# A change to a kernel

A Trainium2 kernel in raw Bass. Each change is traced through the code before it is run; then its result is given, and at the end why.

## The inputs

From the reference program:

~~~python
D_MODEL = 1024
BATCH = 1
SEQ = 512
DEPTH = 2
N_A_LAYERS = DEPTH // 2
N_B_LAYERS = DEPTH - N_A_LAYERS
HEAD_DIM = 64
SB_HEADS = D_MODEL // HEAD_DIM
NSA_HEADS = D_MODEL // HEAD_DIM
NSA_KV_GROUPS = 4
NSA_HPG = NSA_HEADS // NSA_KV_GROUPS
CMP_LEN = 32
CMP_STRIDE = 16
CMP_HIDDEN = 256
SEL_LEN = 64
SEL_TOPK = 16
WINDOW = 512
D_FF = 4 * D_MODEL
ROPE_THETA = 500000.0
ROT_DIM = HEAD_DIM // 4
Q_BLOCK = 128
NORM_EPS = 1e-5
NEG = -1e30
FORCED_SCORE = 1e6
DEPTH_2 = 1
N_META = 16
GRID_W = 64
EPS = 1e-6
A_HEADS = 8
A_HEAD_DIM = 64
A_QK_WIDTH = A_HEADS * 2 * A_HEAD_DIM
A_V_WIDTH = A_HEADS * 2 * A_HEAD_DIM
B_HEADS = 8
B_KV_HEADS = 2
B_GROUP = B_HEADS // B_KV_HEADS
B_HEAD_DIM = 128
B_Q_WIDTH = B_HEADS * B_HEAD_DIM
B_KV_WIDTH = B_KV_HEADS * B_HEAD_DIM
ROPE_THETA_2 = 10000.0
SPLITS = (A_QK_WIDTH, A_QK_WIDTH, A_V_WIDTH, B_Q_WIDTH, B_KV_WIDTH, B_KV_WIDTH, D_MODEL, D_MODEL)
IN_WIDTH = sum(SPLITS)
N_EXPERTS = 16
EXPERT_FF = 512
CAPACITY_FACTOR = 2
def setup_inputs(seed=0):
    out = dict(first_inputs(seed))
    for name, value in second_inputs(seed + 1).items():
        if name != "x":
            out[name + "_2"] = value
    return out
def setup_inputs(seed=0):
    import zlib
    import numpy as np
    out = dict(_drawn_inputs(seed))
    spreads = {}
    factors = {'kv_norm': 8.0,
     'nsa_gate_b': 3.86,
     'g_mix_2': 3.503,
     'lambda_q1_2': 8.0,
     'lambda_k1_2': 3.312,
     'lambda_q2_2': 2.902,
     'g_subln_2': 5.089,
     'g_qnorm_2': 8.0,
     'g_knorm_2': 8.0,
     'g_ffn_2': 3.475}
    for name, (base, spread) in spreads.items():
        noise = np.random.default_rng([zlib.crc32(name.encode()), seed]).standard_normal(out[name].shape)
        drawn = base * np.exp(spread * noise) if base else spread * noise
        out[name] = __import__('jax').numpy.asarray(drawn.astype(out[name].dtype))
    for name, factor in factors.items():
        out[name] = (out[name] * factor).astype(out[name].dtype)
    return out
~~~

## The kernel

This version passes the check below. Parts that the changes do not touch are left out, as marked.

~~~python
from contextlib import ExitStack, contextmanager
import numpy as np
import concourse.bass as bass
from concourse import mybir
F32, BF16, F16, U32 = mybir.dt.float32, mybir.dt.bfloat16, mybir.dt.float16, mybir.dt.uint32
ACT, ALU, AX = mybir.ActivationFunctionType, mybir.AluOpType, mybir.AxisListType
P = 128
D = 1024
KT = D // P
SEQ = 512
QT = SEQ // P
META = 16
# ... lines 13 to 23 left out
CAUSAL = sum(CAUSAL_COLS)
GROUPS = 4
BRANCHES = 3
UNITS = 4 * BRANCHES
CMP_LEN, CMP_STRIDE, CMP_HID = 32, 16, 256
N_CMP = (SEQ - CMP_LEN) // CMP_STRIDE + 1
CMP_KT = CMP_LEN * HD // P
N_GATES = 48
SCORE_AT = [(1, 384), (2, 0), (1, 0), (0, 0)]
PROB_AT = [0, P, 3 * P, 6 * P]
# ... lines 34 to 40 left out
O_TAIL = 128
EXPERTS, CAP, EXPERT_FF = 16, 2 * L2 // 16, 512
# ... lines 43 to 55 left out
def loop(eng, count, **per):
    tallies = per.pop("tallies", [])
    with eng.Fori(0, count) as turn:
        for t, k in tallies:
            t.turn, t.per, t.start = turn, k, t.n
        yield turn
        for t, k in tallies:
            assert t.n - t.start == k, (t.n - t.start, k)
            t.n, t.turn = t.start + k * count, None
class Ring:
# ... lines 66 to 68 left out
    def load(self, sp, name, sources, turns=1):
# ... lines 70 to 73 left out
        for j, s in enumerate(sources):
# ... lines 75 to 78 left out
        def turn_loads(turn):
            for j, s in enumerate(sources):
                if s is None:
                    continue
                slot = (self.at + j) % RING
                sp.wait_ge(self.free, self.at + turn * n + j + 1)
                dst, src = s(self.tile[:, slot, :], turn)
                sp.dma_start(dst, src).then_inc(self.loaded[slot], 16)
# ... lines 87 to 94 left out
    def wait(self, pe, name, j, turn=0):
# ... lines 96 to 98 left out
def cols_tile(w, n_tile):
    def source(slot, turn):
        return (slot.rearrange("p (k n) -> p k n", n=P),
                w[:, bass.ds(n_tile(turn) * P, P)].rearrange("(k p) n -> p k n", p=P))
    return source
def rows_tiles(w, row_tile, col, width=512):
    k = D // width
    def source(slot, turn):
        return (slot.rearrange("p (k n) -> p k n", n=width),
                w[bass.ds(row_tile(turn) * P, k * P), bass.ds(col(turn), width)].rearrange("(k p) n -> p k n", p=P))
    return source
def build_program(nc, A, C, out):
    ctx = ExitStack()
    with ctx:
        def sb(name, shape, dt=F32, stack=ctx):
            return stack.enter_context(nc.sbuf_tensor(name, shape, dt))
# ... lines 115 to 120 left out
        ident_bf = sb("ident_bf", [P, P], BF16)
# ... lines 122 to 129 left out
        bank = [psum[:, k, :] for k in range(8)]
        st = ExitStack()
# ... lines 132 to 143 left out
        st = ExitStack()
# ... lines 145 to 147 left out
        st = ExitStack()
        kv_pairs = sb("kv_pairs", [P, 2, GROUPS, SEQ], stack=st)
        blocks = sb("blocks", [P, 2, CMP_KT, GROUPS * N_CMP], stack=st)
# ... lines 151 to 153 left out
        cmp_x = sb("cmp_x", [P, 2, GROUPS * N_CMP], stack=st)
        cmp_u = sb("cmp_u", [P, 2, GROUPS * N_CMP], stack=st)
        cmp_h = sb("cmp_h", [P, 2, 2, GROUPS * N_CMP], stack=st)
        k_cmp = sb("k_cmp", [P, GROUPS, N_CMP], stack=st)
        v_cmp = sb("v_cmp", [N_CMP, GROUPS, HD], stack=st)
        k_all = sb("k_all", [P, 2, GROUPS, SEQ], stack=st)
        v_all = sb("v_all", [P, 2, QT, GROUPS, HD], stack=st)
        k_grp = sb("k_grp", [P, 2, SEQ], stack=st)
        v_grp = sb("v_grp", [P, 2, QT, HD], stack=st)
        kc_grp = sb("kc_grp", [P, N_CMP], stack=st)
        vc_grp = sb("vc_grp", [N_CMP, HD], stack=st)
        q_raw = sb("q_raw", [P, 2, SEQ], stack=st)
        q_rot = sb("q_rot", [P, 2, SEQ], stack=st)
# ... lines 167 to 170 left out
        rot1 = sb("rot1", [P, P], stack=st)
        probs = sb("probs", [P, 2, CAUSAL], stack=st)
        probs_T = sb("probs_T", [P, 2, CAUSAL], stack=st)
        gate_w = sb("gate_w", [P, KT, N_GATES], stack=st)
        gate_b = sb("gate_b", [P, N_GATES], stack=st)
        gates = sb("gates", [P, QT, N_GATES], stack=st)
        future_neg = sb("future_neg", [P, P], stack=st)
# ... lines 178 to 186 stand in the diff
        sig = sb("sig", [P, 2, L2], stack=st)
        q2 = sb("q2", [P, 2, L2], stack=st)
        k2 = sb("k2", [P, 2, L2], stack=st)
        v2 = sb("v2", [P, 2, T2, P], stack=st)
        prob_a = sb("prob_a", [P, 2, L2], stack=st)
        prob_b = sb("prob_b", [P, 2, L2], stack=st)
        w_T = sb("w_T", [P, 2, T2, P], stack=st)
# ... lines 194 to 214 left out
        st = ExitStack()
# ... lines 216 to 250 left out
        dve_step, act_step = sem("dve_step"), sem("act_step")
# ... lines 252 to 262 left out
        ns_grp, ns_q, ns_qe, ns_s, ns_m, ns_p, ns_f, ns_tt, ns_t, ns_o, ns_oe = (
# ... lines 264 to 269 left out
        gq_b, gq_br, gq_x, gq_sd, gq_s, gq_m, gq_p, gq_f, gq_tt, gq_t, gq_o, gq_oe = (
            sem(f"gq_{s}") for s in ("b", "br", "x", "sd", "s", "m", "p", "f", "tt", "t", "o", "oe"))
# ... lines 272 to 302 left out
        def _(sp):
# ... lines 304 to 306 left out
            for dst, src in ((ident, C["ident"]), (tri_neg, C["tri_neg"]), (past01, C["past01"]), (past_neg, C["past_neg"])):
                sp.dma_start(dst[:, :], src[:, :]).then_inc(const_in, 16)
            for k, g in enumerate((A["norm_gain"][0, 0], A["norm_gain"][0, 1], A["kv_norm"], A["norm_gain"][1, 0],
# ... lines 310 to 322 left out
            for dst, src in ((pos_rows[:, :], A["cmp_pos"].rearrange("c (k l) d -> (c k) (l d)", l=2)),
# ... lines 324 to 328 left out
                sp.dma_start(dst, src).then_inc(nsa_in, 16)
# ... lines 330 to 341 left out
            for dst, src in ((dist[:, :, :], C["dist"]), (cos2[:, :], C["cos2"]), (sin2[:, :], C["sin2"]), (rot2[:, :], C["rot2"]),
# ... lines 343 to 348 left out
                sp.dma_start(dst, src).then_inc(b2_in, 16)
            w = A["w_in_2"][0]
            def head(p):
# ... lines 352 to 365 left out
            for dst, src in ((router_w[:, :, :], A["w_router_2"][0].rearrange("(k p) n -> p k n", p=P)),
                             (slot_no[:, :], C["slot_no"]), (token_no[:, :], C["token_no"])):
                sp.dma_start(dst, src).then_inc(moe_in, 16)
# ... lines 369 to 384 left out
        def norm_act(act, u, eps_rows=None):
# ... lines 386 to 389 left out
            act.sem_inc(norm_sq, 1)
# ... lines 391 to 394 left out
        def norm_dve(dve, u, eps):
            base = norm_base(u)
            dve.wait_ge(norm_sq, u + 1)
            dve.tensor_scalar(rstd[:, :], ssq[:, :], 1.0 / D, eps, ALU.mult, ALU.add).then_inc(norm_ms, 1)
# ... lines 399 to 406 left out
            for t in range(NORM_TILES[u]):
# ... lines 408 to 410 left out
                for c in range(2):
                    dve.wait_ge(norm_tp, 2 * (base + t) + c + 1)
                    src = bank[2 * (t % 2) + c][:, :].rearrange("p (k n) -> p k n", k=4)[:, :, 0:r]
                    dve.tensor_tensor(xT[:, 4 * c:4 * c + 4, t * P:t * P + r], src,
                                      gains[:, GAIN[u], 4 * c:4 * c + 4].unsqueeze(2).broadcast_to([P, 4, r]), ALU.mult).then_inc(norm_ev, 1)
# ... lines 416 to 428 left out
        def plain_norm_dve(dve, u, eps, tiles):
            dve.wait_ge(norm_sq, u + 1)
            dve.tensor_scalar(rstd[:, :], ssq[:, :], 1.0 / D, eps, ALU.mult, ALU.add).then_inc(norm_ms, 1)
# ... lines 432 to 436 left out
        def kv_pe(pe):
            pe.wait_ge(nsa_in, NSA_CONST)
            pe.transpose(bank[7][:, 0:2 * CMP_KT], pos_rows[:, :], ident[0:2 * CMP_KT, 0:2 * CMP_KT]).then_inc(pos_T, 1)
            def tile(n):
# ... lines 441 to 450 left out
                pe.sem_inc(slot_free, 1)
# ... lines 452 to 465 left out
            for c in range(2):
                for k in range(CMP_KT):
# ... lines 468 to 470 left out
                    for e in range(2):
                        last = pe.matmul(bank[4 + 2 * c + e][:, 0:GROUPS * N_CMP], w[:, k % 4, e * P:(e + 1) * P], blocks[:, c, k, :],
                                         start=(k == 0), stop=(k == CMP_KT - 1))
                    if k == CMP_KT - 1:
                        last.then_inc(cmp_mm, 1)
                        pe.wait_ge(cmp_mm, c + 1)
                        pe.sem_inc(slot_free, 1)
# ... lines 478 to 480 left out
            for half in range(2):
                for e in range(2):
                    pe.matmul(bank[0][HD * half:HD * half + HD, 0:GROUPS * N_CMP], cmp_w2[:, 0, e, :], cmp_h[:, 0, e, :],
                              start=(e == 0), stop=(e == 1))
            for g in range(GROUPS):
                for e in range(2):
                    last = pe.matmul(bank[1][0:N_CMP, g * HD:(g + 1) * HD], cmp_h[:, 1, e, g * N_CMP:(g + 1) * N_CMP],
                                     cmp_w2[:, 1, e, :], start=(e == 0), stop=(e == 1))
            last.then_inc(cmp_kv, 1)
        def kv_dve(dve):
            dve.wait_ge(nsa_in, NSA_CONST)
            dve.tensor_copy(future_neg_bf[:, :], future_neg[:, :])
# ... lines 493 to 502 left out
            def take_blocks(c, k0, k1):
                dve.wait_ge(kv_ev, 2 * c + 2)
                for k in range(k0, k1):
                    last = dve.tensor_scalar(blocks[:, c, k, :].rearrange("p (g n) -> p g n", g=GROUPS),
                                             kv_pairs[:, c, :, bass.ds(2 * k, N_CMP, CMP_STRIDE)],
                                             pos_off[:, c * CMP_KT + k:c * CMP_KT + k + 1], None, ALU.add)
                if k1 == CMP_KT:
                    last.then_inc(cmp_blk, 1)
            for br, n0 in ((0, 4), (1, 8)):
# ... lines 512 to 515 left out
                for n in (n0, n0 + 1):
                    raw = (rope_a if n % 2 == 0 else rope_b)
                    dve.wait_ge(kv_rot, KV_ROT[n] + 1)
                    dve_t.inc(dve.tensor_tensor(q_raw[:, 0, :], raw[:, :], cos1[:, :], ALU.mult))
                    step(dve, dve.tensor_tensor(q_raw[:, 1, :], bank[4 + n % 2][:, :], sin1[:, :], ALU.mult))
                    for gi in range(2):
                        r = slice(HD * gi, HD * gi + HD)
                        for half in range(2):
                            last = dve.tensor_tensor(k_all[HD * half:HD * half + HD, br, 2 * (n - n0) + gi, :],
                                                     q_raw[r, 0, :], q_raw[r, 1, :], ALU.add)
# ... lines 526 to 528 left out
                    dve.tensor_copy(v_all[:, br, :, 2 * (n - n0):2 * (n - n0) + 2, :],
                                    bank[(n + 2) % 4][:, :].rearrange("p (t g d) -> p t g d", t=QT, g=2)).then_inc(kv_ev, 1)
                take_blocks(br, 0, CMP_KT)
            for c in range(2):
                dve.wait_ge(cmp_mm, c + 1)
                for e in range(2):
                    last = dve.tensor_copy(cmp_x[:, e, :], bank[4 + 2 * c + e][:, 0:GROUPS * N_CMP])
                step(dve, last)
                step(dve, dve.tensor_tensor(cmp_u[:, :, :], cmp_x[:, :, :], cmp_x[:, :, :], ALU.mult))
                step(dve, dve.tensor_scalar(cmp_u[:, :, :], cmp_u[:, :, :], GELU_C, 1.0, ALU.mult, ALU.add))
                dve.tensor_tensor(cmp_u[:, :, :], cmp_u[:, :, :], cmp_x[:, :, :], ALU.mult).then_inc(cmp_uu, 1)
                dve.wait_ge(cmp_ee, c + 1)
                step(dve, dve.tensor_scalar(cmp_u[:, :, :], cmp_u[:, :, :], 0.5, 0.5, ALU.mult, ALU.add))
# ... lines 542 to 544 left out
            dve.tensor_copy(k_cmp[:, :, :].rearrange("p g n -> p (g n)"), bank[0][:, 0:GROUPS * N_CMP])
            dve.tensor_copy(v_cmp[:, :, :].rearrange("p g d -> p (g d)"), bank[1][0:N_CMP, 0:GROUPS * HD]).then_inc(cmp_out, 1)
# ... lines 547 to 556 left out
        def gates_dve(dve):
            dve.wait_ge(gate_mm, 1)
            dve.tensor_tensor(gates[:, :, :], bank[4][:, 0:QT * N_GATES].rearrange("p (t n) -> p t n", t=QT),
                              gate_b[:, :].unsqueeze(1).broadcast_to([P, QT, N_GATES]), ALU.add).then_inc(gate_x, 1)
            dve.wait_ge(gate_in, 1)
        def gates_act(act):
            act.wait_ge(gate_x, 1)
            act.activation(gates[:, :, :], gates[:, :, :], ACT.Sigmoid).then_inc(gate_in, 1)
# ... lines 565 to 570 stand in the diff
            b, at = SCORE_AT[i]
            return bank[b][:, at:at + P * (i + 1)]
        def nsa_pe(pe, g):
            def project(u):
                slot = ring.wait(pe, "nsa", 4 * u, g)
                mm_T(pe, bank[7 - u][:, :], slot, xT[:, :, 0:SEQ]).then_inc(ns_q, 1)
                pe.wait_ge(ns_q, g * 4 + u + 1)
                pe.sem_inc(slot_free, 4)
            def rotate(u):
                pe.wait_ge(ns_qe, g * 4 + u + 1)
                pe.matmul(bank[7 - u][:, :], rot1[:, :], q_raw[:, u, :], start=True, stop=True).then_inc(ns_q, 1)
            def scores(n):
# ... lines 583 to 601 stand in the diff
                pe.wait_ge(ns_t, g * UNITS + n + 1)
                if br == 0:
                    for i in range(QT):
                        last = pe.transpose(bank[3][0:N_CMP, i * P:(i + 1) * P], probs[:, n % 2, i * N_CMP:(i + 1) * N_CMP], ident[:, :])
                else:
                    for j in range(QT):
                        b, at, _ = PT_AT[j]
                        for i in range(j, QT):
                            last = pe.transpose(bank[b][:, at + (i - j) * P:at + (i - j + 1) * P],
                                                probs[:, n % 2, PROB_AT[i] + j * P:PROB_AT[i] + (j + 1) * P], ident[:, :])
                last.then_inc(ns_tt, 1)
            def weigh(n):
                u, r, br = unit(n)
                pe.wait_ge(ns_t, g * UNITS + n + 2)
                if br == 0:
                    pe.wait_ge(ns_oe, g * 4 + n // BRANCHES + 1)
                    pe.matmul(bank[6][0:HD, :], vc_grp[:, :], probs_T[0:N_CMP, n % 2, 0:SEQ], start=True, stop=False, skip_group_check=True)
                    return
                for j in range(QT):
                    at = PT_AT[j][2]
                    last = pe.matmul(bank[6][0:HD, j * P:SEQ], v_grp[:, br - 1, j, :], probs_T[:, n % 2, at:at + CAUSAL_COLS[j]],
                                     start=False, stop=(br == 2 and j == QT - 1), skip_group_check=True)
                if br == 2:
# ... lines 625 to 631 left out
            for n in range(UNITS):
                if n + 1 < UNITS:
                    scores(n + 1)
                if n:
                    weigh(n - 1)
                transposes(n)
            weigh(UNITS - 1)
# ... lines 639 to 652 stand in the diff
                if br == 0:
                    act.activation(probs_T[0:N_CMP, n % 2, 0:SEQ], bank[3][0:N_CMP, :], ACT.Copy).then_inc(ns_t, 1)
                    return
                act.activation(probs_T[:, n % 2, 0:SEQ], bank[3][:, :], ACT.Copy)
                act.activation(probs_T[:, n % 2, SEQ:2 * SEQ], bank[4][:, :], ACT.Copy)
                act.activation(probs_T[:, n % 2, 2 * SEQ:CAUSAL], bank[5][:, 0:256], ACT.Copy).then_inc(ns_t, 1)
            exps(0)
            for n in range(UNITS):
                if n + 1 < UNITS:
                    exps(n + 1)
                take(n)
        def nsa_dve(dve, g):
            def one(ap):
                return ap.rearrange("p a n -> p (a n)")
            for br in range(2):
                dve.tensor_copy(k_grp[:, br, :], one(k_all[:, br, bass.ds(g, 1), :]))
                dve.tensor_copy(v_grp[:, br, :, :], v_all[:, br, :, bass.ds(g, 1), :].rearrange("p t a d -> p t (a d)"))
            dve.tensor_copy(kc_grp[:, :], one(k_cmp[:, bass.ds(g, 1), :]))
            dve.tensor_copy(vc_grp[:, :], one(v_cmp[:, bass.ds(g, 1), :])).then_inc(ns_grp, 1)
            for u in range(2):
                dve.wait_ge(ns_q, g * 4 + u + 1)
                dve.tensor_scalar(q_raw[:, u, :], bank[7 - u][:, :], HD ** -0.5, None, ALU.mult).then_inc(ns_qe, 1)
            for u in range(2):
                dve.wait_ge(ns_q, g * 4 + 3 + u)
                dve_t.inc(dve.tensor_tensor(rope_a[:, :], q_raw[:, u, :], cos1[:, :], ALU.mult))
# ... lines 678 to 710 stand in the diff
            nsa_out(dve, g, 3)
        def nsa_out(dve, g, head):
            dve.wait_ge(ns_o, g * 4 + head + 1)
            r = slice(HD * (head % 2), HD * (head % 2) + HD)
            dve.tensor_copy(oT[r, bass.ds(g * 2 + head // 2, 1), 0:SEQ].rearrange("p a n -> p (a n)"), bank[6][0:HD, :]).then_inc(ns_oe, 1)
        def two(b, r=P):
            return psum[0:r, b:b + 2, 0:CH2]
        def halves(ap):
            return ap.rearrange("p (c n) -> p c n", c=2)
        def half(c):
            return slice(c * CH2, (c + 1) * CH2)
        def project2(pe, name, j, turn, made, taken, no):
            slot = ring.wait(pe, name, j, turn)
            for c in range(2):
                pe.wait_ge(taken, no + c + 1)
                mm_T(pe, bank[7][:, 0:CH2], slot, xT[:, :, half(c)]).then_inc(made, 1)
                if c:
                    pe.wait_ge(made, no + 2)
                    pe.sem_inc(slot_free, 1)
                yield
        def project_v2(pe, name, j, turn, made, taken, no, slots):
# ... lines 732 to 740 left out
            pe.sem_inc(slot_free, slots)
            yield
        def take2(dve, dst, c, taken):
            dve.tensor_copy(dst[:, half(c)], bank[7][:, 0:CH2]).then_inc(taken, 1)
# ... lines 745 to 756 left out
        def weigh2(pe, n, t, u):
            r = rows_of(t)
            dst = bank[6][:, t * P:(t + 1) * P] if t < QT else bank[5][:, O_TAIL:O_TAIL + META]
            for j in range(T2):
                k = rows_of(j)
                last = pe.matmul(dst, v2[0:k, u, j, :], w_T[0:k, n % 2, j, 0:r], start=(j == 0), stop=(j == T2 - 1))
# ... lines 763 to 767 left out
        def df_pe_head(pe, hd, u, parts):
            parts = iter(parts)
            def scores(t):
# ... lines 771 to 775 left out
                for m in range(2):
                    f = slice(HD * m, HD * m + HD)
                    for c in range(2):
                        dst, k = bank[2 * m + c][0:r, 0:CH2], slice(c * CH2, (c + 1) * CH2)
                        last = pe.matmul(dst, q2[f, u, t * P:t * P + r], k2[f, u, k], start=True, stop=(t == QT), skip_group_check=True)
                        if t < QT:
                            last = pe.matmul(dst, slope[:, u, :], dist[:, t, k], start=False, stop=True, skip_group_check=True)
# ... lines 783 to 811 left out
        def df_act_head(act, hd):
            def exps(t):
                r = rows_of(t)
                act.wait_ge(df_m, hd * T2 + t + 1)
                for m, dst in enumerate((prob_a, prob_b)):
                    last = act.activation(halves(dst[0:r, t % 2, :]), two(2 * m, r), ACT.Exp, bias=top2[0:r, m:m + 1],
                                          scale=HD ** -0.5, accum_out=rsum2[0:r, m:m + 1])
# ... lines 819 to 830 left out
        def df_dve_head(dve, hd, u, take):
            def maxima(t):
                r = rows_of(t)
                dve.wait_ge(df_s, hd * T2 + t + 1)
                for m in range(2):
                    last = dve.reduce_max(top2[0:r, m:m + 1], two(2 * m, r), AX.XY)
                step(dve, last)
                dve.tensor_scalar(top2[0:r, :], top2[0:r, :], -HD ** -0.5, None, ALU.mult).then_inc(df_m, 1)
            maxima(0)
            for t in range(T2):
# ... lines 841 to 846 left out
                dve.scalar_tensor_tensor(a, b, rinv2[0:r, 1:2], a, ALU.mult, ALU.add).then_inc(df_f, 1)
# ... lines 848 to 855 left out
            dve.tensor_scalar(halves(var2[:, :]), two(0), EPS2, None, ALU.add).then_inc(df_v, 1)
# ... lines 857 to 862 left out
        def ready2_dve(dve):
# ... lines 864 to 878 left out
            dve.tensor_scalar(neg_lam[:, :], neg_lam[:, :], -LAM_INIT, None, ALU.add).then_inc(b2_ready, 1)
# ... lines 880 to 886 left out
        def branch_pe(pe, b):
            with loop(pe, 2) as turn:
                for n in range(4):
                    i = turn * 4 + (b * KT + n)
                    for m, src in enumerate((xT, oT)):
                        slot = ring.wait(pe, f"br{b}", 2 * n + m, turn)
# ... lines 893 to 898 left out
                        pe.sem_inc(slot_free, 1)
# ... lines 900 to 906 left out
        def branch_dve(dve, b, per):
            with loop(dve, 2, tallies=[(dve_t, per)]) as turn:
                for n in range(4):
# ... lines 910 to 915 left out
                    else:
                        gated = sig[:, n % 2, :]
                        step(dve, dve.tensor_tensor(halves(gated), halves(gated), two(4 * (n % 2) + 2), ALU.mult))
                        dve.tensor_tensor(m, m, gated, ALU.add).then_inc(br_m, 1)
# ... lines 920 to 924 left out
        def gq_pe_turn(pe, kv):
# ... lines 926 to 987 left out
            pe.sem_inc(slot_free, 2)
        def gq_act_turn(act, kv):
# ... lines 990 to 992 left out
            def exps(n):
                r = rows_of(n % T2)
                act.wait_ge(gq_m, kv * UN + n + 1)
                act.activation(halves(prob_a[0:r, n % 2, :]), two(2 * (n % 2), r), ACT.Exp, bias=top2[0:r, n % 2:n % 2 + 1],
                               scale=P ** -0.5, accum_out=rsum2[0:r, n % 2:n % 2 + 1]).then_inc(gq_p, 1)
# ... lines 998 to 1008 left out
        def gq_dve_turn(dve, kv):
            def piece(tile, what, c):
                dve.wait_ge(gq_b, kv * USES + use_no(tile, what) + c + 1)
# ... lines 1012 to 1019 left out
            def variance(tile, c):
                piece(tile, "mean", c)
                dve.tensor_scalar(var2[:, half(c)], bank[7][:, 0:CH2], EPS2, None, ALU.add).then_inc(gq_br, 1)
# ... lines 1023 to 1029 left out
            def rotated(tile, c):
# ... lines 1031 to 1033 left out
                dve.wait_ge(dve_step, dve_t.value())
                dst = k2[:, 0, half(c)] if tile == 0 else q2[:, (tile - 1) % 2, half(c)]
# ... lines 1036 to 1050 left out
            def maxima(n):
                r, c = rows_of(n % T2), n % 2
                dve.wait_ge(gq_s, kv * UN + n + 1)
                step(dve, dve.reduce_max(top2[0:r, c:c + 1], two(2 * c, r), AX.XY))
                dve.tensor_scalar(top2[0:r, c:c + 1], top2[0:r, c:c + 1], -P ** -0.5, None, ALU.mult).then_inc(gq_m, 1)
# ... lines 1056 to 1081 left out
        def route_pe(pe):
# ... lines 1083 to 1090 left out
            for t in range(T2):
                r = rows_of(t)
                dst = bank[1][0:EXPERTS, t * P:(t + 1) * P] if t < QT else bank[2][0:EXPERTS, 0:META]
# ... lines 1094 to 1108 left out
        def route_act(act):
            act.wait_ge(rt_x, 1)
            act.activation(logits[:, :, :], logits[:, :, :], ACT.Exp).then_inc(rt_e, 1)
        def route_dve(dve):
# ... lines 1113 to 1123 left out
            dve.tensor_tensor(logits[:, :, :], logits[:, :, :], wide(lmax[:, :]), ALU.subtract).then_inc(rt_x, 1)
# ... lines 1125 to 1149 left out
            dve.tensor_scalar(work[:, :], work[:, :], -1.0, None, ALU.add).then_inc(rt_s, 1)
# ... lines 1151 to 1153 left out
            for e in range(EXPERTS):
                if e >= 2:
                    dve.wait_ge(rt_pk, e - 1)
                dve.tensor_tensor(one_hot[:, e % 2, :, :], slot_no[:, :].unsqueeze(1).broadcast_to([P, T2, CAP]),
                                  slot_T[:, :, e:e + 1].broadcast_to([P, T2, CAP]), ALU.is_equal).then_inc(rt_oh, 1)
# ... lines 1159 to 1169 left out
        def ex_up_pe(pe, name, j, turn, i, u):
# ... lines 1171 to 1187 left out
            pe.sem_inc(slot_free, 1)
        def ex_down_pe(pe, name, j, turn, i, u):
# ... lines 1190 to 1205 left out
            pe.sem_inc(slot_free, 1)
# ... lines 1207 to 1230 left out
        def ex_put(pool, i, u):
# ... lines 1232 to 1235 left out
            pool.indirect_dma_start(y_dram[:, :], bass.IndirectOffsetOnAxis(ap=no_put[:, u, :], axis=0), ys[:, u, :], None,
                                    compute_op=ALU.add).then_inc(ex_out, 16)
            pool.wait_ge(ex_out, e * 16 + 16)
            pool.sem_inc(ex_done, 1)
        def ex_get(pool, i, u):
# ... lines 1241 to 1244 left out
            pool.indirect_dma_start(xs[:, u, :], None, u_dram[:, :], bass.IndirectOffsetOnAxis(ap=no_get[:, u, :], axis=0)).then_inc(ex_x[u], 16)
        def mm_T(pe, dst, slot, src, k0=0, k1=KT):
# ... lines 1247 to 1250 left out
        def mm_N(pe, dst, slot, t, r=P):
# ... lines 1252 to 1255 left out
        def sb_project(pe, name, j, turn, p):
            slot = None
            for n, b in ((0, 5), (1, 6)):
                for half in range(2):
# ... lines 1260 to 1263 left out
                    if half:
                        last.then_inc(sb_pj, 1)
                        pe.wait_ge(sb_pj, p * 3 + n + 1)
                        pe.sem_inc(slot_free, 1)
# ... lines 1268 to 1270 left out
            for half in range(2):
                for t in (2 * half, 2 * half + 1):
                    last = mm_N(pe, bank[7][:, t * P:(t + 1) * P], slot, t)
                if half:
                    last.then_inc(sb_pj, 1)
                    pe.wait_ge(sb_pj, p * 3 + 3)
                    pe.sem_inc(slot_free, 2)
                yield
        def sb_pair_pe(pe, p, u, project):
# ... lines 1280 to 1284 left out
            for hh in range(2):
# ... lines 1286 to 1292 left out
                for i in range(QT):
                    n = CAUSAL_COLS[i]
                    for j in range(i, QT):
                        pe.matmul(bank[i][:, n - CAUSAL_COLS[j]:n], (tri_neg if j == i else ones_neg)[:, :],
                                  softp[:, CAUSAL_AT[j]:CAUSAL_AT[j] + CAUSAL_COLS[j]], start=False, stop=False,
                                  skip_group_check=True)
                    pe.matmul(bank[i][:, 0:P], ident_bf[:, :], past_neg_bf[:, :], start=False, stop=True,
                              skip_group_check=True).then_inc(sb_zi, 1)
# ... lines 1301 to 1308 left out
        def w_out_pe(pe):
            for n in range(2):
                for k in range(KT):
# ... lines 1312 to 1319 left out
                    if k == KT - 1:
                        pe.wait_ge(acc_done, 6 * UPD + (n + 1) * T2)
                        pe.sem_inc(slot_free, 1)
                    elif k % 2:
                        last.then_inc(slot_free, 1)
        def accumulate_N(pe, name, lhs, kts, tiles, n_base, bank_wait, turn=0, j0=0, per=0):
            for n in range(2):
                for j in range(kts // 2):
                    w = ring.wait(pe, name, j0 + n * (kts // 2) + j, turn).rearrange("p (k n) -> p k n", n=512)
                    for kk in range(2):
                        k = 2 * j + kk
                        for t in range(tiles):
# ... lines 1332 to 1335 left out
                    if k == kts - 1:
                        pe.wait_ge(acc_done, turn * per + n_base + (n + 1) * tiles)
                        pe.sem_inc(slot_free, 1)
                    else:
                        last.then_inc(slot_free, 1)
        def ff_pe(pe, m, upd):
            with loop(pe, 2) as f:
                for j in range(FF_HALF):
# ... lines 1344 to 1350 left out
                    pe.sem_inc(slot_free, 1)
# ... lines 1352 to 1354 left out
        def _(pe):
            pe.sem_inc(slot_free, RING)
            pe.sem_inc(ex_xt, 2)
# ... lines 1358 to 1363 left out
            with loop(pe, PAIRS // 2 - 1) as turn:
# ... lines 1365 to 1377 left out
            with loop(pe, GROUPS) as g:
                nsa_pe(pe, g)
            pe.wait_ge(ns_oe, 4 * GROUPS + 1)
# ... lines 1381 to 1389 left out
            with loop(pe, HEADS2 // 2 - 1) as turn:
# ... lines 1391 to 1397 left out
            with loop(pe, KV2) as kv:
# ... lines 1399 to 1406 left out
            with loop(pe, EXPERTS // 2 - 1) as turn:
# ... lines 1408 to 1414 left out
        def sb_pair_act(act, p):
            for hh in range(2):
# ... lines 1417 to 1421 left out
                act_t.inc(act.activation(absz[:, :], absz[:, :], ACT.Exp, scale=-1.0))
                act.wait_ge(act_step, act_t.value())
                act.activation(absz[:, :], absz[:, :], ACT.Ln, bias=1.0).then_inc(sb_l, 1)
                for i in range(QT):
                    act.wait_ge(sb_zi, hd * QT + i + 1)
                    act.activation(stick[:, CAUSAL_AT[i]:CAUSAL_AT[i] + CAUSAL_COLS[i]], bank[i][:, 0:CAUSAL_COLS[i]], ACT.Exp).then_inc(sb_a, 1)
        def ff_act(act, m):
            with loop(act, 2) as f:
                for j in range(FF_HALF):
                    n = f * FF_HALF + (m * 2 * FF_HALF + j)
                    act.wait_ge(ff_mm, n + 1)
                    act.wait_ge(ff_hid, n + 1)
                    act.activation(relu[:, j % 2, :], bank[j % 4][:, :], ACT.Relu).then_inc(ff_relu, 1)
        act_t, dve_t = Tally(act_step), Tally(dve_step)
# ... lines 1436 to 1442 stand in the diff
            act.sem_inc(gq_p, 2)
            act.sem_inc(gq_t, 1)
            act.sem_inc(ex_xe, 1)
            act.wait_ge(const_in, ALL_CONST)
            act.wait_ge(gains_in, 1)
            norm_act(act, 0)
            with loop(act, PAIRS // 2 - 1, tallies=[(act_t, 4 * (QT + 1))]) as turn:
# ... lines 1450 to 1461 left out
            with loop(act, GROUPS) as g:
# ... lines 1463 to 1469 left out
            act.activation(lam[:, :], lam[:, :], ACT.Exp).then_inc(lam_e, 1)
# ... lines 1471 to 1473 left out
            with loop(act, HEADS2) as hd:
                df_act_head(act, hd)
            branch_act(act, 0)
            with loop(act, KV2) as kv:
# ... lines 1478 to 1483 left out
            with loop(act, EXPERTS // 2 - 1) as turn:
# ... lines 1485 to 1489 left out
        def step(dve, ins):
            dve_t.inc(ins)
            dve.wait_ge(dve_step, dve_t.value())
# ... lines 1493 to 1500 left out
        def sb_pair_dve(dve, p, u, take):
            for hh in range(2):
                hd = p * 2 + hh
                dve.wait_ge(sb_l, hd + 1)
                for i in range(QT):
                    s = slice(CAUSAL_AT[i], CAUSAL_AT[i] + CAUSAL_COLS[i])
                    dve_t.inc(dve.scalar_tensor_tensor(softp[:, s], bank[i][:, 0:CAUSAL_COLS[i]], 0.0, absz[:, s], ALU.max, ALU.add))
                dve.wait_ge(dve_step, dve_t.value())
# ... lines 1509 to 1519 left out
                dve.tensor_copy(oT[HD * hh:HD * hh + HD, bass.ds(p, 1), 0:SEQ].rearrange("p a n -> p (a n)"),
                                bank[4][0:HD, :]).then_inc(sb_oe, 1)
        def w_out_dve(dve):
            for n in range(2):
                for t in range(T2):
# ... lines 1525 to 1527 left out
                    dve.tensor_tensor(hs, bank[(n * T2 + t) % 8][0:r, :], hs, ALU.add).then_inc(h_upd, 1)
        def residual_dve(dve, done):
            for n in range(2):
                for t in range(QT):
                    dve.wait_ge(acc_done, done + n * QT + t + 1)
                    hs = h[:, t, 512 * n:512 * n + 512]
                    dve.tensor_tensor(hs, bank[4 * (1 - n) + t][:, :], hs, ALU.add).then_inc(h_upd, 1)
        def ff_dve(dve, m, upd):
            with loop(dve, 2) as f:
# ... lines 1537 to 1542 left out
        def _(dve):
            dve.sem_inc(sb_pe, 3)
            dve.sem_inc(sb_oe, 1)
            dve.sem_inc(ff_hid, 2)
            dve.sem_inc(ns_oe, 1)
            dve.sem_inc(df_pe, 1)
            dve.sem_inc(df_v, 1)
            dve.sem_inc(df_oe, 1)
            dve.sem_inc(br_m, 2)
            dve.sem_inc(gq_br, 1)
            dve.sem_inc(gq_oe, 1)
            dve.sem_inc(ex_h, 1)
            dve.sem_inc(ex_he, 1)
            dve.sem_inc(ex_ye, 1)
            dve.sem_inc(ex_done, 2)
            dve_t.inc(dve.memset(ssq[:, :], 0.0))
            dve.memset(ones_neg[:, :], -1.0)
            dve.wait_ge(const_in, ALL_CONST)
            dve.tensor_copy(ident_bf[:, :], ident[:, :])
# ... lines 1562 to 1567 left out
            with loop(dve, PAIRS // 2 - 1, tallies=[(dve_t, 4 * QT)]) as turn:
                sb_pair_dve(dve, turn * 2, 0, True)
                sb_pair_dve(dve, turn * 2 + 1, 1, True)
            sb_pair_dve(dve, PAIRS - 2, 0, True)
            sb_pair_dve(dve, PAIRS - 1, 1, False)
            residual_dve(dve, 0)
            norm_dve(dve, 1, EPS1)
            ff_dve(dve, 0, UPD)
            norm_dve(dve, 2, EPS1)
# ... lines 1577 to 1583 stand in the diff
            ff_dve(dve, 1, 4 * UPD)
            dve.wait_ge(gain_in, 16)
            plain_norm_dve(dve, 5, EPS1, QT)
            ready2_dve(dve)
            norm_dve(dve, 6, EPS2)
            for n in range(6):
                df_take(dve, n, 0, 0)
            with loop(dve, HEADS2 // 2 - 1, tallies=[(dve_t, 2 * (4 * T2 + 2))]) as turn:
# ... lines 1592 to 1596 left out
            with loop(dve, KV2, tallies=[(dve_t, 50)]) as kv:
# ... lines 1598 to 1604 left out
            with loop(dve, EXPERTS // 2 - 1, tallies=[(dve_t, 4)]) as turn:
# ... lines 1606 to 1615 left out
        def _(pool):
# ... lines 1617 to 1629 left out
            with loop(pool, EXPERTS // 2 - 1) as turn:
# ... lines 1631 to 1666 left out
def constants():
# ... lines 1668 to 1670 left out
    cmp_ok = (CMP_STRIDE * np.arange(N_CMP) + CMP_LEN - 1)[None, None, :] <= tok[:, :, None]
    cos1, sin1, rot1 = rope_tables_1()
    cos2, sin2, rot2 = rope_tables_2()
    return {
# ... lines 1675 to 1678 left out
        "cmp_neg": np.where(cmp_ok, f(0), f(-1e30)).astype(f),
        "cmp_any": cmp_ok.any(-1).astype(f),
# ... lines 1681 to 1699 left out
~~~

## The check

Each version is built for the chip and then run in the instruction-level simulator with its race detector on. The run must end, and the outputs must be finite and agree with the reference within bounds. A version can fail by a data race, a semaphore race, a deadlock, NaN or inf, wrong values, a read of memory that it has not written, or a refusal by the build. The simulator fills memory that was never written with NaN and refuses most reads of bytes that still belong to an earlier tile.

## Change 1, to the kernel above

~~~diff
--- before.py
+++ after.py
@@ -178,9 +178,9 @@
         future_neg_bf = sb("future_neg_bf", [P, P], BF16, stack=st)
         cmp_neg = sb("cmp_neg", [P, QT, N_CMP], stack=st)
         cmp_any = sb("cmp_any", [P, QT], stack=st)
-        top = sb("top", [P, QT], stack=st)
-        rsum = sb("rsum", [P, QT], stack=st)
-        factor = sb("factor", [P, QT], stack=st)
+        top = sb("top", [P, 2, QT], stack=st)
+        rsum = sb("rsum", [P, 2, QT], stack=st)
+        factor = sb("factor", [P, 2, QT], stack=st)
         st.close()
         st = ExitStack()
         merged = sb("merged", [P, KT, L2], stack=st)
@@ -565,6 +565,17 @@
         def unit(n):
             head, br = n // BRANCHES, n % BRANCHES
             return head // 2, slice(HD * (head % 2), HD * (head % 2) + HD), br
+        PIECES = ((3,), (2, 0), (1,))
+        PER_HEAD = 1 + 2 * len(PIECES)
+        def piece(n, k):
+            head, br = n // BRANCHES, n % BRANCHES
+            return head * PER_HEAD + (3 * br - 2 + k if br else 0)
+        def piece_before(n, k):
+            head, br = n // BRANCHES, n % BRANCHES
+            return piece(n, 0) + (-1, (-4, -3, -1)[k], k - 3)[br]
+        PER_GROUP = 4 * PER_HEAD
+        def pieces(br):
+            return PIECES if br else (range(QT),)
         def score_bank(i, br):
             if br == 0:
                 return bank[2][:, 256 + 32 * i:256 + 32 * i + N_CMP]
@@ -583,19 +594,19 @@
                 u, r, br = unit(n)
                 if n == 0:
                     pe.wait_ge(ns_grp, g + 1)
-                pe.wait_ge(ns_p, g * UNITS + n + 1)
-                for i in (3, 2, 0, 1) if br else range(QT):
-                    q = slice(i * P, (i + 1) * P)
-                    if br == 0:
-                        last = pe.matmul(score_bank(i, 0), q_raw[r, u, q], kc_grp[r, :], start=True, stop=True)
-                        continue
-                    if n < 2 or n == 7:
-                        pe.wait_ge(ns_qe, g * 4 + 3 + u)
-                    dst = score_bank(i, br)
-                    pe.matmul(dst, q_rot[r, u, q], k_grp[r, br - 1, 0:P * (i + 1)], start=True, stop=False, skip_group_check=True)
-                    last = pe.matmul(dst[:, i * P:(i + 1) * P], ident_bf[:, :], future_neg_bf[:, :], start=False, stop=True,
-                                     skip_group_check=True)
-                last.then_inc(ns_s, 1)
+                if n in (1, 7):
+                    pe.wait_ge(ns_qe, g * 4 + 3 + u)
+                for k, tiles in enumerate(pieces(br)):
+                    pe.wait_ge(ns_p, g * PER_GROUP + piece_before(n, k) + 4)
+                    for i in tiles:
+                        q, dst = slice(i * P, (i + 1) * P), score_bank(i, br)
+                        if br == 0:
+                            last = pe.matmul(dst, q_raw[r, u, q], kc_grp[r, :], start=True, stop=True)
+                            continue
+                        pe.matmul(dst, q_rot[r, u, q], k_grp[r, br - 1, 0:P * (i + 1)], start=True, stop=False, skip_group_check=True)
+                        last = pe.matmul(dst[:, i * P:(i + 1) * P], ident_bf[:, :], future_neg_bf[:, :], start=False, stop=True,
+                                         skip_group_check=True)
+                    last.then_inc(ns_s, 1)
             def transposes(n):
                 _, _, br = unit(n)
                 pe.wait_ge(ns_f, g * UNITS + n + 1)
@@ -639,14 +650,15 @@
         def nsa_act(act, g):
             def exps(n):
                 _, _, br = unit(n)
-                act.wait_ge(ns_m, g * UNITS + n + 1)
-                if br == 0:
-                    act.activation(probs[:, n % 2, 0:QT * N_CMP], probs[:, n % 2, 0:QT * N_CMP], ACT.Exp).then_inc(ns_p, 1)
-                    return
-                for i in range(QT):
-                    last = act.activation(probs[:, n % 2, PROB_AT[i]:PROB_AT[i] + P * (i + 1)], score_bank(i, br), ACT.Exp,
-                                          bias=top[:, i:i + 1], accum_out=rsum[:, i:i + 1])
-                last.then_inc(ns_p, 1)
+                for k, tiles in enumerate(pieces(br)):
+                    act.wait_ge(ns_m, g * PER_GROUP + piece(n, k) + 1)
+                    if br == 0:
+                        act.activation(probs[:, n % 2, 0:QT * N_CMP], probs[:, n % 2, 0:QT * N_CMP], ACT.Exp).then_inc(ns_p, 1)
+                        return
+                    for i in tiles:
+                        last = act.activation(probs[:, n % 2, PROB_AT[i]:PROB_AT[i] + P * (i + 1)], score_bank(i, br), ACT.Exp,
+                                              bias=top[:, n % 2, i:i + 1], accum_out=rsum[:, n % 2, i:i + 1])
+                    last.then_inc(ns_p, 1)
             def take(n):
                 _, _, br = unit(n)
                 act.wait_ge(ns_tt, g * UNITS + n + 1)
@@ -678,33 +690,41 @@
                 step(dve, dve.tensor_tensor(rope_b[:, :], bank[7 - u][:, :], sin1[:, :], ALU.mult))
                 dve.tensor_tensor(q_rot[:, u, :], rope_a[:, :], rope_b[:, :], ALU.add).then_inc(ns_qe, 1)
                 dve.wait_ge(ns_qe, g * 4 + 3 + u)
+            def cmp_probs(n):
+                return probs[:, n % 2, 0:QT * N_CMP].rearrange("p (t n) -> p t n", t=QT)
+            def maxima(n):
+                br, p = n % BRANCHES, cmp_probs(n)
+                for k, tiles in enumerate(pieces(br)):
+                    dve.wait_ge(ns_s, g * PER_GROUP + piece(n, k) + 1)
+                    if br == 0:
+                        s = bank[2][:, 256:384].rearrange("p (t n) -> p t n", t=QT)[:, :, 0:N_CMP]
+                        step(dve, dve.tensor_tensor(p, s, cmp_neg[:, :, :], ALU.add))
+                        step(dve, dve.reduce_max(top[:, n % 2, :], p, AX.X))
+                        dve.tensor_tensor(p, p, top[:, n % 2, :].unsqueeze(2).broadcast_to([P, QT, N_CMP]), ALU.subtract).then_inc(ns_m, 1)
+                        return
+                    for i in tiles:
+                        last = dve.reduce_max(top[:, n % 2, i:i + 1], score_bank(i, br), AX.X, negate=True)
+                    last.then_inc(ns_m, 1)
+            maxima(0)
             for n in range(UNITS):
                 head, br = n // BRANCHES, n % BRANCHES
-                p = probs[:, n % 2, 0:QT * N_CMP].rearrange("p (t n) -> p t n", t=QT)
-                dve.wait_ge(ns_s, g * UNITS + n + 1)
+                p = cmp_probs(n)
+                if n + 1 < UNITS:
+                    maxima(n + 1)
+                dve.wait_ge(ns_p, g * PER_GROUP + piece(n, len(pieces(br)) - 1) + 4)
+                sums = rsum[:, n % 2, :]
                 if br == 0:
-                    s = bank[2][:, 256:384].rearrange("p (t n) -> p t n", t=QT)[:, :, 0:N_CMP]
-                    step(dve, dve.tensor_tensor(p, s, cmp_neg[:, :, :], ALU.add))
-                    step(dve, dve.reduce_max(top[:, :], p, AX.X))
-                    dve.tensor_tensor(p, p, top[:, :].unsqueeze(2).broadcast_to([P, QT, N_CMP]), ALU.subtract).then_inc(ns_m, 1)
-                else:
-                    for i in range(QT):
-                        last = dve.reduce_max(top[:, i:i + 1], score_bank(i, br), AX.X)
-                    step(dve, last)
-                    dve.tensor_scalar(top[:, :], top[:, :], -1.0, None, ALU.mult).then_inc(ns_m, 1)
-                dve.wait_ge(ns_p, g * UNITS + n + 2)
+                    step(dve, dve.reduce_sum(sums, p, AX.X))
+                step(dve, dve.reciprocal(factor[:, n % 2, :], sums))
+                gate = gates[:, :, bass.ds(g * 4 + (br * 16 + head), 1)].rearrange("p t a -> p (t a)")
+                step(dve, dve.tensor_tensor(factor[:, n % 2, :], factor[:, n % 2, :], gate, ALU.mult))
                 if br == 0:
-                    step(dve, dve.reduce_sum(rsum[:, :], p, AX.X))
-                step(dve, dve.reciprocal(factor[:, :], rsum[:, :]))
-                gate = gates[:, :, bass.ds(g * 4 + (br * 16 + head), 1)].rearrange("p t a -> p (t a)")
-                step(dve, dve.tensor_tensor(factor[:, :], factor[:, :], gate, ALU.mult))
-                if br == 0:
-                    step(dve, dve.tensor_tensor(factor[:, :], factor[:, :], cmp_any[:, :], ALU.mult))
-                    dve.tensor_tensor(p, p, factor[:, :].unsqueeze(2).broadcast_to([P, QT, N_CMP]), ALU.mult).then_inc(ns_f, 1)
+                    step(dve, dve.tensor_tensor(factor[:, n % 2, :], factor[:, n % 2, :], cmp_any[:, :], ALU.mult))
+                    dve.tensor_tensor(p, p, factor[:, n % 2, :].unsqueeze(2).broadcast_to([P, QT, N_CMP]), ALU.mult).then_inc(ns_f, 1)
                 else:
                     for i in range(QT):
                         rows = probs[:, n % 2, PROB_AT[i]:PROB_AT[i] + P * (i + 1)]
-                        last = dve.tensor_scalar(rows, rows, factor[:, i:i + 1], None, ALU.mult)
+                        last = dve.tensor_scalar(rows, rows, factor[:, n % 2, i:i + 1], None, ALU.mult)
                     last.then_inc(ns_f, 1)
                 if br == 0 and head:
                     nsa_out(dve, g, head - 1)
@@ -1436,7 +1456,7 @@
         @block.scalar
         def _(act):
             act.sem_inc(ff_relu, 4)
-            act.sem_inc(ns_p, 1)
+            act.sem_inc(ns_p, 3)
             act.sem_inc(ns_t, 1)
             act.sem_inc(df_p, 1)
             act.sem_inc(df_t, 1)
@@ -1577,7 +1597,7 @@
             kv_dve(dve)
             norm_dve(dve, 3, EPS1)
             gates_dve(dve)
-            with loop(dve, GROUPS, tallies=[(dve_t, 52)]) as g:
+            with loop(dve, GROUPS, tallies=[(dve_t, 44)]) as g:
                 nsa_dve(dve, g)
             residual_dve(dve, 3 * UPD)
             norm_dve(dve, 4, EPS1)
~~~

### Trace

1. The diff in order.
 - `top`, `rsum`, `factor` grow from `[P, QT]` to `[P, 2, QT]`, 48 more bytes per partition in all.
 - New helpers `PIECES`, `piece`, `piece_before`, `pieces`, and `PER_GROUP` = 4 * 7 = 28.
 - `scores`: waits on `ns_p` and increments `ns_s` per piece (banks 0, 1, 2); the `ns_qe` wait moves ahead of the loop.
 - `exps`: waits on `ns_m` and increments `ns_p` per piece; `top` and `rsum` are indexed by `n % 2`.
 - `nsa_dve`: new `maxima(n)` runs one unit ahead, uses `reduce_max(..., negate=True)`, and drops the separate multiply by -1.
 - Initial `ns_p` goes from 1 to 3; the `dve_t` tally from 52 to 44.

2. Is piece numbering consistent with banks? `SCORE_AT = [(1, 384), (2, 0), (1, 0), (0, 0)]` puts tile 3 in bank 0, tiles 2 and 0 in bank 1, tile 1 in bank 2 columns 0..255. The br 0 scores use bank 2 from column 256. `PIECES = ((3,), (2, 0), (1,))` is therefore one bank per piece. Indices within head h: br 0 at 7h, br 1 at 7h+1..3, br 2 at 7h+4..6. Head 3 ends at 27, so 28 per group agrees.

3. Does `piece_before` name the last user of the same bank? For br 0: 7h-1, the previous br 2 piece 2, bank 2. For br 1: 7h+1-4 = 7(h-1)+4 (bank 0), 7h+1-3 = 7(h-1)+5 (bank 1), 7h+1-1 = 7h (the br 0 scores, bank 2). For br 2: 7h+4+k-3 = 7h+1+k, br 1 piece k. All match. With 3 initial counts, piece m finished means `ns_p` = m+4, which is the wait's value.
 First trips, g=0: n=0 waits for 3; n=1 waits for 1, 2, 4. Middle, n=5 (head 1, br 2): 8+4, 9+4, 10+4. Last, n=11: 22+4, 23+4, 24+4. For g=1, n=0 waits for 28-1+4 = 31, which is all 28 pieces plus 3. Only the scalar engine increments it, in order.

4. Can a bank be touched by two engines at once? Per bank the chain is matmul, `ns_s`, vector read, `ns_m`, scalar Exp, `ns_p`, next matmul. In piece (2, 0) both reductions precede the single `ns_m`, and both Exps precede `ns_p`, so bank 1 is never read by both engines. For br 0 the bank-2 read is the `tensor_tensor` adding `cmp_neg`, followed by `step`; `ns_p` comes after it through `ns_m`. The Trainium skill's PSUM page says that two engines on one bank and quadrant collide even at different columns; separation by bank, not address, is what this numbering gives. Overlap exists only between different banks.

5. Do the start flags spoil an open sum? In bank 1 tile 2 is started, its diagonal block added and stopped before tile 0's `start=True` clears the bank's bits. Data survive such a clear and tile 2 needs no more adds. In bank 2 the br 0 scores have been consumed before tile 1 starts. Closed.

6. Does `maxima(n + 1)` overwrite probabilities still being read? For br 0 at n+1=3 it writes `probs` slot 1, last used by unit 1. It waits for `ns_s` of unit 3. The tensor engine issues scores(3) in turn 2, after transposes(1) of turn 1, and the skill's tensor engine page states that matmuls complete in program order. Transposes(1) in turn waited for `ns_f` of unit 1, so the factor multiplies are also past. For br 1 and 2 the scalar Exp writes the slot after `ns_m`, which follows the same `ns_s`.

7. Are the doubled statistics safe? `top[:, (n+1)%2]` was read by exps(n-1), or by the vector engine's own subtraction if unit n-1 is br 0; the vector engine waited for that unit's last `ns_p` in turn n-1, before `maxima(n + 1)` in turn n. `rsum` slot (n+1)%2 was read by the reciprocal of turn n-1 under `step`, before `ns_m` of unit n+1 is sent. `factor` slot n%2 was last read in turn n-2 and every later write follows many `step` waits. Across groups 12 is even, so slots keep alternating. The final wait of turn n, `piece(n, len(...)-1) + 4`, covers all accumulator writes: for n=1 it is 3+4 = 7, initial 3 plus four pieces. Each of the four `rsum` columns is written, since the pieces together hold tiles 3, 2, 0, 1.

8. Does dropping a `step` leave a stale read on the vector engine? The old `step(dve, last)` guarded the read by the -1 multiply, which is gone. The remaining consumer is the scalar engine's `bias=top[...]`, behind `ns_m` on the piece's last reduction. The br 0 reduction to subtraction still has `step`. `reduce_max` with `negate=True` reads one PSUM input and writes fp32 SBUF, legal for the engine. The Trainium skill does not say whether the builder takes that keyword; it appears nowhere else in the printed lines, so a small doubt stays.

9. Is the tally right? Rope gives 2 * 2 = 4. Each br 0 unit: add, max, sum, reciprocal, gate, `cmp_any` = 6, times 4 = 24. Each other unit: reciprocal, gate = 2, times 8 = 16. Total 44. The same counting on the old code gives 4 + 24 + 24 = 52.

10. Can the new lookahead deadlock? Vector turn n first needs scores(n+1). The tensor engine issues these at the start of turn n, after transposes(n-1), which need `ns_f(n-1)` from vector turn n-1. scores(n+1) need at most the Exps of unit n, whose `ns_m` came from `maxima(n)` in turn n-1; the scalar queue runs exps(n) before take(n-1). At head changes, turn 3: `nsa_out(0)` waits for weigh(2), issued after scores(4), needing take(2), which the scalar queue places after exps(3); `maxima(3)` has already fed it. weigh(3) waits for `ns_oe` in turn 4, after nsa_out(0). At n=11 no lookahead is made, and nsa_out(3) follows. No cycle.

11. Is `q_rot` ready? The old condition with br nonzero meant n=1 and n=7; `n in (1, 7)` keeps both, with u=0 and u=1, values g*4+3 and g*4+4. Units 2, 4, 5 and 8, 10, 11 follow in queue order. The rope writes precede `maxima(0)`, so the wait can be met.

12. Names: the local `piece(tile, what, c)` in `gq_dve_turn` shadows only inside that function. Any other use of `ns_p`, `top` or `piece` in omitted lines cannot be checked.

13. Forecast: no fault follows from the printed lines. The riskiest new access is the tensor engine rewriting a score bank while the other pieces are still being exponentiated; it is closed by `pe.wait_ge(ns_p, g * PER_GROUP + piece_before(n, k) + 4)`. The version is expected to pass, with the keyword `negate` as the remaining doubt.

Verdict before the run: it passes the check (chance of passing: 88 in 100).

### Result

The version passed the check.

## Why change 1 passed

A near version failed with a data race:

~~~text
RaceCondition: Single-core race (core 0)
WRITE(factor) without proper synchronization with prior op READ(factor) which is DVE instruction #504, but this WRITE is only synchronized with DVE instructions through #503.
Prior Instruction I-9122 : DVE TensorScalarPtr wait:S[dve_step]>=R[DVE_tmp_9119] out=[dt.float32@probs_set:[[2560, 128], [1, 128]]] in=[dt.float32@probs_set:[[2560, 128], [1, 128]], dt.float32@factor_set:[[4, 128], [1, 1]]] op0=AluOpType.mult reverse0=False op1=AluOpType.bypass reverse1=False apply_transpose=False is_tensor_scalar_addr=False is_scalar_tensor_tensor=False is_tensor_tensor_scan=False negate_second_output=False 
[cut]
~~~

From that version to this one:

~~~diff
--- before.py
+++ after.py
@@ -181,5 +181,5 @@
         top = sb("top", [P, 2, QT], stack=st)
         rsum = sb("rsum", [P, 2, QT], stack=st)
-        factor = sb("factor", [P, QT], stack=st)
+        factor = sb("factor", [P, 2, QT], stack=st)
         st.close()
         st = ExitStack()
@@ -716,14 +716,14 @@
                 if br == 0:
                     step(dve, dve.reduce_sum(sums, p, AX.X))
-                step(dve, dve.reciprocal(factor[:, :], sums))
+                step(dve, dve.reciprocal(factor[:, n % 2, :], sums))
                 gate = gates[:, :, bass.ds(g * 4 + (br * 16 + head), 1)].rearrange("p t a -> p (t a)")
-                step(dve, dve.tensor_tensor(factor[:, :], factor[:, :], gate, ALU.mult))
+                step(dve, dve.tensor_tensor(factor[:, n % 2, :], factor[:, n % 2, :], gate, ALU.mult))
                 if br == 0:
-                    step(dve, dve.tensor_tensor(factor[:, :], factor[:, :], cmp_any[:, :], ALU.mult))
-                    dve.tensor_tensor(p, p, factor[:, :].unsqueeze(2).broadcast_to([P, QT, N_CMP]), ALU.mult).then_inc(ns_f, 1)
+                    step(dve, dve.tensor_tensor(factor[:, n % 2, :], factor[:, n % 2, :], cmp_any[:, :], ALU.mult))
+                    dve.tensor_tensor(p, p, factor[:, n % 2, :].unsqueeze(2).broadcast_to([P, QT, N_CMP]), ALU.mult).then_inc(ns_f, 1)
                 else:
                     for i in range(QT):
                         rows = probs[:, n % 2, PROB_AT[i]:PROB_AT[i] + P * (i + 1)]
-                        last = dve.tensor_scalar(rows, rows, factor[:, i:i + 1], None, ALU.mult)
+                        last = dve.tensor_scalar(rows, rows, factor[:, n % 2, i:i + 1], None, ALU.mult)
                     last.then_inc(ns_f, 1)
                 if br == 0 and head:
~~~

The place most easily broken is the rewrite of `factor` in the last turn.

In turns 1 to 10, `maxima(n + 1)` waits on `ns_s` for scores that the tensor engine issues after `transposes(n-1)`. Those transposes waited for `ns_f` of unit n-1, so the previous unit's `factor` reads are ordered. At n=11, `if n + 1 < UNITS:` skips that wait. The `ns_p` wait does not replace it, because unit 11's `ns_m` was sent from turn 10 before turn 10's multiplies.

With one `factor` buffer, turn 11's `reciprocal` then overwrites what turn 10 (br 1) is reading. The message fits: the read, #504, is a `TensorScalarPtr` on 128 `probs` columns, which only i=0 has. The write is ordered only through #503, likely the gate multiply closed by turn 10's `step`. The message names neither the turn nor the writer, so turn 11's `reciprocal` is the likely partner.

Here `factor[:, n % 2, :]` makes turn 11 write slot 1, last read in turn 9, and turn 10's `step` waits lie between. The rule comes from the message: for two vector-engine instructions such as these, the write must be synchronized with the prior read, even on one engine. In the old kernel `step(dve, last)` after the maxima, or the br 0 steps, stood before every `reciprocal`. The chip's behaviour is not run.

The trace in hindsight. The forecast was right. Step 7 decided it: `factor` slot n%2 "was last read in turn n-2", with at least the two `step` waits of turn n-1 in between. It did not single out turn 11, where the lookahead wait is absent. Step 13 ranked the score-bank rewrite as riskiest, while the near version failed on `factor`. The waits 1, 2, 4, the value 31, the tallies 44 and 52 and the 48 bytes all recount. The result settles step 8's doubt: the build accepts `negate=True`. Step 12 rested on left-out lines for other uses of `ns_p` and `top`; the check found no fault there.

To carry over. When part of a unit's work moves one turn ahead on the same engine, check in the last turn, where the lookahead is skipped, which wait still orders the rewrite of each small shared buffer after the previous unit's reads.
